# A change to a kernel

A Trainium2 kernel in raw Bass. Each change is traced through the code before it is run; then its result is given, and at the end why.

## The inputs

From the reference program:

~~~python
D_MODEL = 1024
BATCH = 1
SEQ = 256
DEPTH = 1
A_HEADS = 8
A_HEAD_DIM = 64
A_WIDTH = A_HEADS * A_HEAD_DIM
MOBA_BLOCK = 256
MOBA_TOPK = 3
MOBA_QCHUNK = 128
M_HEADS = 4
M_HEAD_DIM = 128
M_WIDTH = M_HEADS * M_HEAD_DIM
M_CONV = 4
M_CHUNK = 64
N_EXPERTS = 32
TOP_K = 4
D_FF = 1024
SWIGLU_LIMIT = 7.0
SWIGLU_ALPHA = 1.702
MOE_BLOCK = 256
ROPE_THETA = 10000.0
EPS = 1e-6
NEG = -1e30
IN_SIZES = (A_WIDTH, A_WIDTH, A_WIDTH, M_WIDTH, M_WIDTH, M_WIDTH, M_WIDTH, M_HEADS, M_HEADS, D_MODEL, D_MODEL)
IN_SPLITS = tuple(sum(IN_SIZES[:i + 1]) for i in range(len(IN_SIZES) - 1))
IN_COLS = sum(IN_SIZES)
kernel_name = 'hybrid_moba_mlstm_moe_block'
_drawn_inputs = setup_inputs
def setup_inputs(seed: int = 0) -> dict:
    key = jax.random.key(seed)
    ks = jax.random.split(key, 18)
    f32 = jnp.float32
    L = DEPTH
    def nrm(k, shape, scale):
        return jax.random.normal(k, shape, f32) * scale
    return {
        'x': nrm(ks[0], (BATCH, SEQ, D_MODEL), 1.0),
        'norm_mix_w': 1.0 + nrm(ks[1], (L, D_MODEL), 0.02),
        'w_in': nrm(ks[2], (L, D_MODEL, IN_COLS), D_MODEL ** -0.5),
        'm_conv_w': nrm(ks[3], (L, M_CONV, 2 * M_WIDTH), M_CONV ** -0.5),
        'm_conv_b': nrm(ks[4], (L, 2 * M_WIDTH), 0.01),
        'm_gate_bias': jnp.concatenate([nrm(ks[5], (L, M_HEADS), 0.1),
                                        3.0 + 3.0 * jax.random.uniform(ks[6], (L, M_HEADS), f32)], axis=-1),
        'm_head_norm_w': 1.0 + nrm(ks[7], (L, M_WIDTH), 0.02),
        'w_branch': nrm(ks[8], (L, A_WIDTH + M_WIDTH, D_MODEL), A_WIDTH ** -0.5),
        'w_out': nrm(ks[9], (L, D_MODEL, D_MODEL), D_MODEL ** -0.5),
        'norm_ffn_w': 1.0 + nrm(ks[10], (L, D_MODEL), 0.02),
        'w_router': nrm(ks[11], (L, D_MODEL, N_EXPERTS), D_MODEL ** -0.5),
        'b_router': nrm(ks[12], (L, N_EXPERTS), 0.01),
        'w_mlp1': nrm(ks[13], (L, N_EXPERTS, D_MODEL, 2 * D_FF), D_MODEL ** -0.5),
        'b_mlp1': nrm(ks[14], (L, N_EXPERTS, 2 * D_FF), 0.01),
        'w_mlp2': nrm(ks[15], (L, N_EXPERTS, D_FF, D_MODEL), D_FF ** -0.5),
        'b_mlp2': nrm(ks[16], (L, N_EXPERTS, D_MODEL), 0.01),
        'norm_final_w': 1.0 + nrm(ks[17], (D_MODEL,), 0.02),
    }
def setup_inputs(seed=0):
    import zlib
    import numpy as np
    out = dict(_drawn_inputs(seed))
    spreads = {}
    factors = {'m_conv_b': 3.531,
     'm_head_norm_w': 2.82,
     'b_mlp1': 8.0,
     'b_mlp2': 8.0,
     'norm_final_w': 2.869}
    for name, (base, spread) in spreads.items():
        noise = np.random.default_rng([zlib.crc32(name.encode()), seed]).standard_normal(out[name].shape)
        drawn = base * np.exp(spread * noise) if base else spread * noise
        out[name] = __import__('jax').numpy.asarray(drawn.astype(out[name].dtype))
    for name, factor in factors.items():
        out[name] = (out[name] * factor).astype(out[name].dtype)
    return out
~~~

## The kernel

This version passes the check below. Parts that the changes do not touch are left out, as marked.

~~~python
from contextlib import ExitStack
import numpy as np
import concourse.bass as bass
from concourse import mybir
F32 = mybir.dt.float32
I32 = mybir.dt.int32
ALU = mybir.AluOpType
ACT = mybir.ActivationFunctionType
AX = mybir.AxisListType.X
P = 128
S = 256
TT = S // P
D = 1024
KB = D // P
AH, ADH = 8, 64
MH, MDH = 4, 128
# ... lines 17 to 19 left out
E = 32
TOPK = 4
FF = 1024
C = 64
# ... lines 24 to 28 left out
N = 512
# ... lines 30 to 39 left out
ITEMS = E + S * TOPK // C
# ... lines 41 to 43 left out
K_MASK, K_MASKT, K_LOWER, K_ONES = 320, 448, 576, 704
K_IOTA, K_SEL, K_END = 832, 1088, 1600
# ... lines 46 to 64 left out
def build(nc, x, norm_mix_w, w_in, m_conv_w, m_conv_b, m_gate_bias, m_head_norm_w, w_branch, w_out,
          norm_ffn_w, w_router, b_router, w_mlp1, b_mlp1, w_mlp2, b_mlp2, norm_final_w, table, out):
    with ExitStack() as ctx:
        def sb(name, shape, dt=F32):
            return ctx.enter_context(nc.sbuf_tensor(name, shape, dt))
        def sem(name):
            return ctx.enter_context(nc.semaphore(name))
        ring = sb("ring", [P, RING, SLOT])
        cst = sb("cst", [P, K_END])
        xs = sb("xs", [P, TT, D])
        xn = sb("xn", [P, TT, D])
        xnT = sb("xnT", [P, KB, S])
        rows = sb("rows", [60, P])
        cols = sb("cols", [P, 60])
        gbias = sb("gbias", [MH, 2])
        wgate = sb("wgate", [P, KB, 2 * MH])
        wr = sb("wr", [P, KB, E])
        brt = sb("brt", [P, E])
# ... lines 83 to 88 stand in the diff
        vaug = sb("vaug", [P, TT, MH, MDH + 1])
        av = sb("av", [P, TT, AW])
        smo = sb("smo", [P, TT, MW])
        sga = sb("sga", [P, TT, D])
        sgm = sb("sgm", [P, TT, D])
        hm = sb("hm", [P, TT, MH, MDH])
        dn = sb("dn", [P, MH, 3, TT])
        hs = sb("hs", [P, 4, TT, MH])
        qk = sb("qk", [P, 2, TT, AW])
        rt = sb("rt", [P, 2, AW])
        am = sb("am", [P, AH, 4, TT])
        qkT = xn[:, :, :].rearrange("p a (b s) -> p (a b) s", s=S)
# ... lines 101 to 111 left out
        mgT = xnT
        lg = sb("lg", [P, TT, 6, E])
        mx8 = sb("mx8", [P, TT, 16])
        pos = sb("pos", [P, TT, E + 1])
        gate = sb("gate", [P, TT, E + 1])
        gateT = sb("gateT", [E, S])
        cnt = sb("cnt", [1, 5, E])
        first_item = sb("first_item", [1, E + 2], I32)
        item_expert = sb("item_expert", [1, ITEMS + 1], I32)
# ... lines 121 to 127 stand in the diff
        sig = moe2[:, 0:N]
        actT = moe2[:, N:2 * N].rearrange("p (j c) -> p j c", j=4)
        yw = moe2[:, 2 * N:3 * N]
        oneh = hm[:, :, 0, 0:C]
        gated = hm[:, :, 1, :]
        gatedT = smo[:, 0, 0:S]
        B = [ctx.enter_context(nc.psum_tensor(f"bank{i}", [P, N], F32)) for i in range(8)]
        s_wffn = sem("norm_ffn_w_in")
        s_x, s_cst, s_small, s_small2 = sem("x_in"), sem("constants_in"), sem("small_in"), sem("late_small_in")
        landed = [sem(f"slot{i}_landed") for i in range(RING)]
        slots_used = sem("slots_used")
        sumsq, meansq, root, rstd = sem("sumsq"), sem("meansq"), sem("root"), sem("rstd")
        xn_ready = sem("xn_ready")
        rows_turned, cols_ready = sem("rows_turned"), sem("cols_ready")
        xT_turned, xT_even, xT_odd = sem("xT_turned"), sem("xT_even"), sem("xT_odd")
        gates_done, grow, gexp = sem("gates_done"), sem("gate_rows"), sem("gate_exp")
        pads = sem("pads")
        taken = {n: sem(f"taken_{n}") for n in SLICES}
        conv, silu_sig, silu = sem("conv"), sem("silu_sigmoid"), sem("silu")
        mbc, gcols, gcols_act, diag, wexp = sem("m_broadcast"), sem("gate_cols"), sem("gate_cols_exp"), sem("diag"), sem("w_exp")
        mqk_done, wqk, mpv, mden, mh = sem("m_qk"), sem("w_times_qk"), sem("m_pv"), sem("m_den"), sem("m_h")
        hnorm, hroot, ym = sem("head_norm"), sem("head_root"), sem("y_m")
        rope = sem("rope")
        qkT_turned, qkT_ready = sem("qkT_turned"), sem("qkT_ready")
        scored, masked, smax, nsmax = sem("scored"), sem("masked"), sem("score_max"), sem("neg_max")
        probs, psum_r, pnorm = sem("probs"), sem("prob_recip"), sem("prob_normed")
        p_turned, pT_ready, apv, yaT_ready = sem("p_turned"), sem("pT_ready"), sem("a_pv"), sem("yaT_ready")
        ym_turned, ymT_ready = sem("ym_turned"), sem("ymT_ready")
        branched, gated_br, merged = sem("branched"), sem("gated_branch"), sem("merged")
        mg_turned, mgT_ready, mixed, resid = sem("merged_turned"), sem("mergedT_ready"), sem("mixed"), sem("resid")
        logits_done, router = sem("logits_done"), sem("router")
        rexp = sem("router_exp")
# ... lines 160 to 172 stand in the diff
        def wcol(i):
            return cols[:, i:i + 1]
        NORM_MIX, NORM_FFN, CONV_W, CONV_B, HEAD_W = 0, 8, 16, 48, 56
# ... lines 176 to 179 left out
        def wslice(n):
            return slab(2 * n, 2).rearrange("p a (k n) -> p (a k) n", n=N)
# ... lines 182 to 186 left out
        def _(sp):
            sp.dma_start(xs[:, :, :], x[0].rearrange("(t p) d -> p t d", p=P)).then_inc(s_x, 16)
            sp.dma_start(cst[:, :], table[:, :]).then_inc(s_cst, 16)
            sp.wait_ge(s_small, 16 * 8)
            for n, name in enumerate(SLICES):
                if 2 * n >= RING:
                    sp.wait_ge(slots_used, 2 * n + 2 - RING)
                src = w_in2[:, COL[name]:COL[name] + N].rearrange("(k p) n -> p k n", p=P)
# ... lines 195 to 213 left out
            sp.wait_ge(tabled, 1)
# ... lines 215 to 219 left out
        def _(pool):
# ... lines 221 to 224 left out
            pool.wait_ge(tabled, 1)
            with pool.Fori(1, E) as e:
                before = pool.value_load(first_item[0:1, bass.ds(e, 1)], min_val=1, max_val=ITEMS - 1)
                pool.wait_ge(b1_free, before)
                pool.dma_start(b1row, b_mlp1[0, bass.ds(e, 1), :]).then_inc(b1_in, 16)
        @block.scalar
        def _(act):
# ... lines 232 to 236 left out
            for g in range(2):
                act.dma_start(gbias[:, g:g + 1], m_gate_bias[0, g * MH:(g + 1) * MH].rearrange("(h a) -> h a", a=1))\
                   .then_inc(s_small, 16)
            act.dma_start(wgate[:, :, :], w_in2[:, O_MI:O_MI + 2 * MH].rearrange("(k p) n -> p k n", p=P))\
# ... lines 241 to 246 stand in the diff
            def take(name, outs, func=ACT.Copy):
                n = SLICES.index(name)
                act.wait_ge(slots_used, 2 * n + 2)
                for j in range(2):
                    src = B[2 * (n % 2) + j][:, :]
                    dst = outs(j)
# ... lines 253 to 258 stand in the diff
                act.wait_ge(xT_turned, k // 2 + 1)
                nc.scalar.activation(xnT[:, k, :], B[4 + k // 2][:, (k % 2) * S:(k % 2 + 1) * S], ACT.Copy,
                                     scale=wcol(NORM_MIX + k)).then_inc(xT_odd, 1)
            act.wait_ge(grow, 3)
            nc.scalar.activation(gr[:, 3, :], gr[:, 2, :], ACT.Exp, scale=-1.0).then_inc(gexp, 1)
            act.wait_ge(grow, 4)
            nc.scalar.activation(gr[:, 3, :], gr[:, 3, :], ACT.Ln).then_inc(gexp, 1)
# ... lines 266 to 274 left out
            nc.scalar.activation(gcol[:, 1, :, :], B[6][:, 8:16].rearrange("p (t h) -> p t h", t=TT), ACT.Exp)\
              .then_inc(gcols_act, 1)
            act.wait_ge(diag, 1)
            for h in range(MH):
                off = B[4 + h // 2][:, (h % 2) * S + P:(h % 2) * S + 2 * P]
                for b, (src, s0) in enumerate(((dg[:, 2 * h, :], 0), (off, 0), (dg[:, 2 * h + 1, :], 1))):
                    nc.scalar.activation(wm[:, h, b, :], src, ACT.Exp, bias=gcol[:, 0, s0, h:h + 1]).then_inc(wexp, 1)
# ... lines 282 to 284 left out
            nc.scalar.activation(hs[:, 2, :, :], hs[:, 1, :, :], ACT.Sqrt).then_inc(hroot, 1)
            def softmax(h):
# ... lines 287 to 289 left out
                for t in range(TT):
                    lo, hi = (0, P) if t == 0 else (P, 3 * P)
                    nc.scalar.activation(ps[:, h % 4, lo:hi], B[4 + h % 4][:, lo:hi], ACT.Exp,
                                         bias=am[:, h, 1, t:t + 1], scale=ADH ** -0.5,
                                         accum_out=am[:, h, 2, t:t + 1]).then_inc(probs, 1)
            for h in range(4):
                softmax(h)
            take("ga0", lambda j: sga[:, j, 0:N], ACT.Sigmoid)
            take("ga1", lambda j: sga[:, j, N:D], ACT.Sigmoid)
            act.wait_ge(rope, 2 * TT)
            act.dma_start(b2, b_mlp2[0]).then_inc(s_small2, 16)
            for h in range(4, AH):
                softmax(h)
            take("gm0", lambda j: sgm[:, j, 0:N], ACT.Sigmoid)
            take("gm1", lambda j: sgm[:, j, N:D], ACT.Sigmoid)
            act.wait_ge(ym, 3)
            act.dma_start(wffn, norm_ffn_w[0:1, :].broadcast_to([P, D])).then_inc(s_wffn, 16)
            act.wait_ge(apv, 4)
            act.dma_start(wfin, norm_final_w.rearrange("(a d) -> a d", a=1).broadcast_to([P, D]))\
               .then_inc(s_small2, 16)
            for t in range(TT):
                for b in range(2):
                    act.wait_ge(mg_turned, 2 * t + b + 1)
# ... lines 313 to 330 stand in the diff
                act.wait_ge(glu_ready, i + 1)
                nc.scalar.activation(sig, glu, ACT.Sigmoid, scale=ALPHA).then_inc(sig_ready, 1)
                take_xg(i + 2)
                act.wait_ge(turned_b, i + 1)
                nc.scalar.activation(actT[:, 2:4, :], B[4][:, 0:2 * P].rearrange("p (j c) -> p j c", j=2), ACT.Copy)\
# ... lines 336 to 341 stand in the diff
                act.dma_start(out[0, t * P:(t + 1) * P, :], xn[:, t, :]).then_inc(out_sem, 16)
        @block.tensor
        def _(pe):
            mm = nc.tensor.matmul
            def turn(i):
                pe.wait_ge(xn_ready, TT * (i + 1))
                for k in range(KB):
                    for t in range(TT):
                        last = nc.tensor.transpose(B[4 + k // 2][:, (k % 2) * S + t * P:(k % 2) * S + (t + 1) * P],
                                                   xn[:, t, k * P:(k + 1) * P], ident)
                    if k % 2:
                        last.then_inc(xT_turned, 1)
            def project(n):
# ... lines 355 to 363 stand in the diff
                    if n < 2:
                        for f in range(2):
                            for k in range(KB):
                                last = mm(bank[:, f * S:(f + 1) * S], w[:, k, (2 * j + f) * P:(2 * j + f + 1) * P],
                                          xnT[:, k, :], start=(k == 0), stop=(k == KB - 1))
                    else:
                        for k in range(KB):
                            last = mm(bank[:, :], xnT[:, k, j * P:(j + 1) * P], w[:, k, :],
                                      start=(k == 0), stop=(k == KB - 1))
                last.then_inc(slots_used, 2)
            pe.wait_ge(s_cst, 16)
            pe.wait_ge(s_small, 16 * 8)
            nc.tensor.transpose(B[0][:, 0:60], rows[:, :], ident[0:60, 0:60]).then_inc(rows_turned, 1)
            turn(0)
# ... lines 378 to 389 stand in the diff
                mm(B[4 + h // 2][:, (h % 2) * S:(h % 2 + 1) * S], cst[0:MH, K_SEL + P * h:K_SEL + P * (h + 1)],
                   gr[:, 6, :], start=True, stop=True).then_inc(mbc, 1)
            for g, row in enumerate((5, 7)):
                for t in range(TT):
                    last = nc.tensor.transpose(B[6][:, 8 * g + MH * t:8 * g + MH * (t + 1)],
                                               gr[:, row, t * P:(t + 1) * P], ident[0:MH, 0:MH])
            last.then_inc(mbc, 1)
            project(2)
            project(3)
            pe.wait_ge(silu, 2 * MH)
            for h in range(MH):
# ... lines 401 to 403 left out
                mm(B[4 + h][:, 0:S], mqk[:, MH + h, 0:P], mqk[:, h, :], start=True, stop=True)
                mm(B[4 + h][:, S:S + P], mqk[:, MH + h, P:S], mqk[:, h, P:S], start=True, stop=True)\
                    .then_inc(mqk_done, 1)
            project(4)
            pe.wait_ge(taken["mv"], 2)
            for h in range(MH):
# ... lines 410 to 413 left out
                mm(o[:, S:S + MDH + 1], wm[:, h, 2, :], vaug[:, 1, h, :], start=False, stop=True).then_inc(mpv, 1)
# ... lines 415 to 424 left out
            def scores(h):
# ... lines 426 to 431 left out
                mm(o[:, P:3 * P], q[:, P:S], k[:, :], start=True, stop=True).then_inc(scored, 1)
# ... lines 433 to 509 left out
            for c in range(2 * TT):
                t, n = c // 2, c % 2
                pe.wait_ge(mgT_ready, 2 * (t + 1))
                for k in range(KB):
                    last = mm(B[c][:, :], mgT[:, k, t * P:(t + 1) * P], wblock(Q_OUT, k)[:, n * N:(n + 1) * N],
                              start=(k == 0), stop=(k == KB - 1))
# ... lines 516 to 520 left out
            pe.wait_ge(s_small2, 16 * 4)
            pe.wait_ge(xT_even, 6)
            pe.wait_ge(xT_odd, 6)
            for t in range(TT):
                for k in range(KB):
# ... lines 526 to 532 stand in the diff
            mm(B[5][0:1, 0:E], ones[:, 0:1], sel[1], start=False, stop=True).then_inc(counted, 1)
# ... lines 534 to 578 stand in the diff
                        last = mm(B[4 + u][g * C:(g + 1) * C, :], ones[0:1, 0:C],
# ... lines 580 to 597 stand in the diff
                                               actv[:, j * P:(j + 1) * P], ident)
                    if j == 1:
                        last.then_inc(turned_a, 1)
                last.then_inc(turned_b, 1)
                for j in range(4):
# ... lines 603 to 609 stand in the diff
                    for h in range(2):
                        for g in range(2):
                            last = mm(B[7][g * C:(g + 1) * C, :], actT[:, j, h * C:(h + 1) * C],
# ... lines 613 to 634 stand in the diff
            dve.wait_ge(rows_turned, 1)
            v.tensor_copy(cols[:, :], B[0][:, 0:60]).then_inc(cols_ready, 1)
            dve.wait_ge(cols_ready, 1)
            for k in (0, 1, 4, 5):
                dve.wait_ge(xT_turned, k // 2 + 1)
                v.tensor_scalar(xnT[:, k, :], B[4 + k // 2][:, (k % 2) * S:(k % 2 + 1) * S], wcol(NORM_MIX + k),
# ... lines 641 to 647 stand in the diff
            dve.wait_ge(gexp, 1)
            v.tensor_scalar(gr[:, 3, :], gr[:, 3, :], 1.0, None, ALU.add).then_inc(grow, 1)
            dve.wait_ge(gexp, 2)
            v.scalar_tensor_tensor(out=gr[:, 4, :], in0=gr[:, 1, :], scalar=0.0, in1=gr[:, 3, :],
                                   op0=ALU.min, op1=ALU.subtract).then_inc(grow, 1)
            dve.wait_ge(grow, 5)
            v.tensor_tensor_scan(gr[:, 2, :], gr[:, 4, :], gr[:, 4, :], 0.0, ALU.add, ALU.bypass).then_inc(grow, 1)
            dve.wait_ge(grow, 6)
            v.tensor_tensor(gr[:, 5, :], gr[:, 0, :], gr[:, 2, :], ALU.subtract).then_inc(grow, 1)
            dve.wait_ge(grow, 7)
            v.tensor_tensor_scan(gr[:, 4, :], gr[:, 5, :], gr[:, 5, :], 0.0, ALU.max, ALU.bypass).then_inc(grow, 1)
            dve.wait_ge(grow, 8)
            v.tensor_scalar(gr[:, 6, :], gr[:, 4, :], -1.0, None, ALU.mult).then_inc(grow, 1)
            v.scalar_tensor_tensor(out=gr[:, 7, :], in0=gr[:, 2, :], scalar=-1.0, in1=gr[:, 4, :],
                                   op0=ALU.mult, op1=ALU.subtract).then_inc(grow, 1)
            def convolve(g):
                dve.wait_ge(taken["mk" if g else "mq"], 2)
                for j in range(CONV - 1, -1, -1):
                    for b in range(MH * g, MH * (g + 1)):
# ... lines 667 to 670 left out
                        else:
                            dve.wait_ge(conv, MH * CONV * g + MH * (CONV - 2 - j) + (b - MH * g) + 1)
                            v.scalar_tensor_tensor(out=mqk[:, b, :], in0=pre[:, b, j:j + S], scalar=w,
                                                   in1=mqk[:, b, :], op0=ALU.mult, op1=ALU.add).then_inc(conv, 1)
            def silu_mul(g):
                dve.wait_ge(silu_sig, g + 1)
                for b in range(MH * g, MH * (g + 1)):
                    v.scalar_tensor_tensor(out=mqk[:, b, :], in0=mqk[:, b, :], scalar=MDH ** -0.5 if g else 1.0,
                                           in1=sg[:, b, :], op0=ALU.mult, op1=ALU.mult).then_inc(silu, 1)
            def rotate(g):
# ... lines 681 to 683 left out
                for t in range(TT):
# ... lines 685 to 690 left out
                    v.tensor_tensor(a, src, cos, ALU.mult).then_inc(rope_step, 1)
                    v.tensor_tensor(b[:, :, 32:64], src[:, :, 0:32], sin, ALU.mult).then_inc(rope_step, 1)
                    v.tensor_tensor(b[:, :, 0:32], src[:, :, 32:64], sin, ALU.mult).then_inc(taken[name], 1)
# ... lines 694 to 696 left out
                    v.tensor_tensor(o[:, :, 32:64], a[:, :, 32:64], b[:, :, 32:64], ALU.add).then_inc(rope_step, 1)
                    dve.wait_ge(rope_step, 4 * (TT * g + t) + 4)
                    dve.sem_inc(rope, 1)
# ... lines 700 to 713 left out
            dve.sem_inc(diag, 1)
            rotate(0)
            for h in range(MH):
# ... lines 717 to 719 left out
                v.tensor_tensor(w, B[4 + h][:, 0:3 * P], w, ALU.mult).then_inc(wqk, 1)
            rotate(1)
            dve.wait_ge(gcols_act, 1)
            for h in range(MH):
# ... lines 724 to 726 left out
                v.tensor_scalar(dn[:, h, 2, :], den, -1.0, None, ALU.mult).then_inc(mden, 1)
# ... lines 728 to 732 left out
                v.reciprocal(dn[:, h, 1, :], dn[:, h, 0, :]).then_inc(mden, 1)
# ... lines 734 to 741 left out
            v.tensor_tensor(hsq, hall, hall, ALU.mult).then_inc(hnorm, 1)
            dve.wait_ge(hnorm, 1)
            v.tensor_reduce(hs[:, 0, :, :].rearrange("p t h -> p (t h)"), hsq.rearrange("p (a d) -> p a d", a=8),
                            AX, ALU.add).then_inc(hnorm, 1)
            dve.wait_ge(hnorm, 2)
            v.tensor_scalar(hs[:, 1, :, :], hs[:, 0, :, :], 1.0 / MDH, EPS, ALU.mult, ALU.add).then_inc(hnorm, 1)
# ... lines 748 to 752 left out
            v.reciprocal(hs[:, 3, :, :], hs[:, 2, :, :]).then_inc(ym, 1)
            dve.wait_ge(ym, 1)
            v.tensor_tensor(h8, h8, hs[:, 3, :, :].rearrange("p t h -> p (t h)").unsqueeze(2).broadcast_to([P, 8, MDH]),
                            ALU.mult).then_inc(ym, 1)
            dve.wait_ge(ym, 2)
            dve.wait_ge(taken["mo"], 2)
            v.tensor_tensor(hall, hall, smo[:, :, :].rearrange("p t n -> p (t n)"), ALU.mult).then_inc(ym, 1)
            mask = cst[:, K_MASK:K_MASK + P]
            def head_max(h):
                dve.wait_ge(scored, h + 1)
                o = B[4 + h % 4]
                for t in range(TT):
                    d = o[:, 2 * P * t:2 * P * t + P]
                    v.tensor_tensor(d, d, mask, ALU.add).then_inc(masked, 1)
                dve.wait_ge(masked, 2 * h + 2)
                for t in range(TT):
                    lo, hi = (0, P) if t == 0 else (P, 3 * P)
                    v.tensor_reduce(am[:, h, 0, t:t + 1], o[:, lo:hi], AX, ALU.max).then_inc(smax, 1)
                dve.wait_ge(smax, 2 * h + 2)
                v.tensor_scalar(am[:, h, 1, :], am[:, h, 0, :], -ADH ** -0.5, None, ALU.mult).then_inc(nsmax, 1)
            def head_norm(h):
                dve.wait_ge(probs, 2 * h + 2)
                v.reciprocal(am[:, h, 3, :], am[:, h, 2, :]).then_inc(psum_r, 1)
# ... lines 776 to 797 left out
            for b in range(MH):
                dve.wait_ge(ym_turned, b // 2 + 1)
                v.tensor_scalar(ymT[:, b, :], B[4 + b // 2 * 2 + 1][:, (b % 2) * S:(b % 2 + 1) * S], wcol(HEAD_W + b),
                                None, ALU.mult).then_inc(ymT_ready, 1)
            dve.wait_ge(taken["gm1"], 2)
            for c in range(2 * TT):
# ... lines 804 to 808 left out
                cut = slice(n * N, (n + 1) * N)
                v.tensor_tensor(sga[:, t, cut], B[2 - 2 * (c % 2)][:, :], sga[:, t, cut], ALU.mult).then_inc(gated_br, 1)
                v.tensor_tensor(sgm[:, t, cut], B[2 - 2 * (c % 2) + 1][:, :], sgm[:, t, cut], ALU.mult).then_inc(gated_br, 1)
                dve.wait_ge(gated_br, 2 * c + 2)
                v.tensor_tensor(mg[:, t, cut], sga[:, t, cut], sgm[:, t, cut], ALU.add).then_inc(merged, 1)
            for c in range(2 * TT):
                t, n = c // 2, c % 2
                cut = slice(n * N, (n + 1) * N)
                if c < 2 * TT - 1:
                    dve.wait_ge(mixed, c + 1)
# ... lines 819 to 827 stand in the diff
                v.scalar_tensor_tensor(out=xn[:, t, :], in0=xs[:, t, :], scalar=st[:, 6 + t:7 + t], in1=wffn,
                                       op0=ALU.mult, op1=ALU.mult).then_inc(xn_ready, 1)
            for b in (0, 2):
                dve.wait_ge(xT_turned, 4 + b + 1)
# ... lines 832 to 884 stand in the diff
                v.scalar_tensor_tensor(out=pos[:, t, 0:E], in0=B[6][:, t * E:(t + 1) * E], scalar=1.0,
                                       in1=lg[:, t, 1, :], op0=ALU.add, op1=ALU.mult).then_inc(pos_step, 1)
            dve.wait_ge(pos_step, 2)
            v.tensor_scalar(pos[:, :, 0:E], pos[:, :, 0:E], -1.0, None, ALU.add).then_inc(pos_ready, 1)
            v.memset(pos[:, :, E:E + 1], -1.0).then_inc(pos_ready, 1)
            v.memset(gate[:, :, E:E + 1], 0.0).then_inc(pos_ready, 1)
            dve.wait_ge(gate_turned, 1)
            v.tensor_copy(gateT[:, :], B[7][0:E, 0:S]).then_inc(gateT_ready, 1)
            dve.wait_ge(pos_ready, 3)
            dve.wait_ge(gateT_ready, 1)
            dve.sem_inc(pos_ready, 1)
# ... lines 896 to 919 stand in the diff
                v.tensor_scalar(glu, B[4][:, :], LIMIT, None, ALU.min).then_inc(glu_ready, 1)
                v.tensor_scalar(lin, B[5][:, :], LIMIT, -LIMIT, ALU.min, ALU.max).then_inc(lin_ready, 1)
                dve.wait_ge(glu_ready, i + 1)
                dve.wait_ge(lin_ready, i + 1)
                v.scalar_tensor_tensor(out=lin, in0=lin, scalar=1.0, in1=glu, op0=ALU.add, op1=ALU.mult)\
                 .then_inc(glin, 1)
                dve.wait_ge(glin, i + 1)
                dve.wait_ge(sig_ready, i + 1)
# ... lines 928 to 941 stand in the diff
                                       op0=ALU.mult, op1=ALU.mult).then_inc(normed, 1)
_INS = ["x", "norm_mix_w", "w_in", "m_conv_w", "m_conv_b", "m_gate_bias", "m_head_norm_w", "w_branch", "w_out",
        "norm_ffn_w", "w_router", "b_router", "w_mlp1", "b_mlp1", "w_mlp2", "b_mlp2", "norm_final_w"]
# ... lines 945 to 960 left out
~~~

## The check

Each version is built for the chip and then run in the instruction-level simulator with its race detector on. The run must end, and the outputs must be finite and agree with the reference within bounds. A version can fail by a data race, a semaphore race, a deadlock, NaN or inf, wrong values, a read of memory that it has not written, or a refusal by the build. The simulator fills memory that was never written with NaN and refuses most reads of bytes that still belong to an earlier tile.

## Change 1, to the kernel above

~~~diff
--- before.py
+++ after.py
@@ -83,6 +83,7 @@
         st = sb("st", [P, 16])
         pre = sb("pre", [P, 2 * MH, S + 3])
         mqk = sb("mqk", [P, 2 * MH, S])
+        warm = sb("warm", [1, 1])
         gr = sb("gr", [MH, 8, S])
         gcol = sb("gcol", [P, 2, TT, MH])
         wm = sb("wm", [P, MH, 3, P])
@@ -121,7 +122,8 @@
         item_sum = sb("item_sum", [1, ITEMS + 1])
         moe = sga[:, :, :].rearrange("p t n -> p (t n)")
         moe2 = sgm[:, :, :].rearrange("p t n -> p (t n)")
-        xgT = moe[:, 0:N].rearrange("p (k s) -> p k s", k=KB)
+        xgT = moe[:, 0:N].rearrange("p (j g s) -> p j g s", j=4, g=2)
+        xg = moe2[:, 3 * N:4 * N]
         glu = moe[:, N:2 * N]
         lin = moe[:, 2 * N:3 * N]
         actv = moe[:, 3 * N:4 * N]
@@ -160,13 +162,15 @@
         ranked, pos_ready, counted, tabled = sem("ranked"), sem("pos_ready"), sem("counted"), sem("tabled")
         gate_turned, gateT_ready = sem("gate_turned"), sem("gateT_ready")
         b1_in, b1_free = sem("b1_in"), sem("b1_free")
-        onehot, gath, xg_ready = sem("onehot"), sem("gathered"), sem("xg_ready")
+        onehot, gath, xg_out, xg_turned, xg_ready = (sem("onehot"), sem("gathered"), sem("xg_out"), sem("xg_turned"),
+                                                      sem("xg_ready"))
         gated_ready, gt_turned, gT_ready = sem("gated_ready"), sem("gates_turned"), sem("gatedT_ready")
         glu_ready, lin_ready, sig_ready, act_ready = sem("glu_ready"), sem("lin_ready"), sem("sigmoid_ready"), sem("act_ready")
         turned_a, turned_b, actT_a, actT_b = sem("act_turned_a"), sem("act_turned_b"), sem("actT_a_ready"), sem("actT_b_ready")
         yw_ready, scat, normed = sem("y_ready"), sem("scattered"), sem("normed")
         rope_step, diag_half, router_step = sem("rope_step"), sem("diag_half"), sem("router_step")
         count_step, pos_step, glin = sem("count_step"), sem("pos_step"), sem("glu_times_lin")
+        warmed, neg_top, chosen, gates_ready = sem("warmed"), sem("neg_top"), sem("chosen"), sem("gates_ready")
         out_sem = sem("out_stored")
         ident = cst[:, K_ID:K_ID + P]
         ones = cst[:, K_ONES:K_ONES + P]
@@ -241,6 +245,14 @@
                .then_inc(s_small, 16)
             act.dma_start(wr[:, :, :], w_router[0].rearrange("(k p) n -> p k n", p=P)).then_inc(s_small2, 16)
             act.dma_start(brt[:, :], b_router[0:1, :].broadcast_to([P, E])).then_inc(s_small2, 16)
+            def preload(func):
+                nc.scalar.activation(warm[:, :], cst[0:1, K_ONES:K_ONES + 1], func).then_inc(warmed, 1)
+            def squares(i):
+                for t in range(TT):
+                    if i:
+                        act.wait_ge(resid, 2 * TT * (i - 1) + 2 * (t + 1))
+                    nc.scalar.activation(xn[:, t, :], xs[:, t, :], ACT.Square, accum_out=st[:, t:t + 1])\
+                      .then_inc(sumsq, 1)
             def norm_root(i):
                 act.wait_ge(meansq, i + 1)
                 nc.scalar.activation(st[:, 4:6], st[:, 2:4], ACT.Sqrt).then_inc(root, 1)
@@ -253,6 +265,8 @@
                     if len(dst.shape) == 3:
                         src = src.rearrange("p (a b) -> p a b", a=dst.shape[1])
                     nc.scalar.activation(dst, src, func).then_inc(taken[name], 1)
+            act.wait_ge(s_x, 16)
+            squares(0)
             norm_root(0)
             act.wait_ge(cols_ready, 1)
             for k in (2, 3, 6, 7):
@@ -313,18 +327,20 @@
                     src = B[4 + 2 * t + b][:, :].rearrange("p (k s) -> p k s", k=4)
                     nc.scalar.activation(mgT[:, 4 * b:4 * b + 4, t * P:(t + 1) * P], src, ACT.Copy)\
                       .then_inc(mgT_ready, 1)
+            preload(ACT.Sqrt)
+            squares(1)
             norm_root(1)
             for b in (1, 3):
                 act.wait_ge(xT_turned, 4 + b + 1)
                 nc.scalar.activation(xnT[:, 2 * b:2 * b + 2, :], B[4 + b][:, :].rearrange("p (k s) -> p k s", k=2),
                                      ACT.Copy).then_inc(xT_odd, 1)
-            act.wait_ge(router, 4)
+            preload(ACT.Exp)
+            act.wait_ge(neg_top, 1)
             for t in range(TT):
                 nc.scalar.activation(lg[:, t, 2, :], lg[:, t, 0, :], ACT.Exp, bias=mx8[:, t, 8:9]).then_inc(rexp, 1)
             def take_xg(ready):
                 act.wait_ge(gath, ready)
-                nc.scalar.activation(xgT, B[6][:, :].rearrange("p (k s) -> p k s", k=KB), ACT.Copy)\
-                  .then_inc(xg_ready, 1)
+                nc.scalar.activation(xg, B[6][:, :], ACT.Copy).then_inc(xg_out, 1)
             take_xg(1)
             items = act.value_load(first_item[0:1, E:E + 1], min_val=1, max_val=ITEMS - 1)
             with act.Fori(0, items) as i:
@@ -336,6 +352,8 @@
                   .then_inc(actT_b, 1)
                 act.wait_ge(slots_used, i * PER_EXPERT + (Q_MOE + PER_EXPERT))
                 nc.scalar.activation(yw, B[7][:, :], ACT.Copy).then_inc(yw_ready, 1)
+            preload(ACT.Sqrt)
+            squares(2)
             norm_root(2)
             for t in range(TT):
                 act.wait_ge(normed, t + 1)
@@ -355,9 +373,7 @@
                 name = SLICES[n]
                 w = wslice(n)
                 pe.wait_ge(landed[slot_of(2 * n)], 16 * (loads_before(2 * n) + 1))
-                if n < 2:
-                    pe.wait_ge(grow, 2)
-                else:
+                if n >= 2:
                     pe.wait_ge(taken[SLICES[n - 2]], 2)
                 for j in range(2):
                     bank = B[2 * (n % 2) + j]
@@ -378,12 +394,12 @@
             pe.wait_ge(cols_ready, 1)
             pe.wait_ge(xT_even, 4)
             pe.wait_ge(xT_odd, 4)
+            project(0)
             for g in range(2):
                 for k in range(KB):
-                    last = mm(B[g][0:MH, 0:S], wgate[:, k, g * MH:(g + 1) * MH], xnT[:, k, :],
+                    last = mm(B[4 + g][0:MH, 0:S], wgate[:, k, g * MH:(g + 1) * MH], xnT[:, k, :],
                               start=(k == 0), stop=(k == KB - 1))
                 last.then_inc(gates_done, 1)
-            project(0)
             project(1)
             pe.wait_ge(grow, 10)
             for h in range(MH):
@@ -526,7 +542,7 @@
                     last = mm(B[4][:, t * E:(t + 1) * E], xnT[:, k, t * P:(t + 1) * P], wr[:, k, :],
                               start=(k == 0), stop=(k == KB - 1))
             last.then_inc(logits_done, 1)
-            pe.wait_ge(router, 8)
+            pe.wait_ge(chosen, 1)
             sel = [lg[:, t, 1, :] for t in range(TT)]
             lower = cst[:, K_LOWER:K_LOWER + P]
             mm(B[5][0:1, 0:E], ones[:, 0:1], sel[0], start=True, stop=False)
@@ -534,45 +550,45 @@
             mm(B[6][:, 0:E], lower, sel[0], start=True, stop=True)
             mm(B[6][:, E:2 * E], lower, sel[1], start=True, stop=False)
             mm(B[6][:, E:2 * E], ones, sel[0], start=False, stop=True).then_inc(ranked, 1)
-            pe.wait_ge(router, 14)
+            pe.wait_ge(gates_ready, 1)
             for t in range(TT):
                 last = nc.tensor.transpose(B[7][0:E, t * P:(t + 1) * P], gate[:, t, 0:E], ident)
             last.then_inc(gate_turned, 1)
+            pe.wait_ge(tabled, 1)
+            pe.wait_ge(pos_ready, 4)
+            def gather(ready):
+                pe.wait_ge(onehot, ready)
+                for t in range(TT):
+                    for g in range(2):
+                        last = mm(B[6][g * C:(g + 1) * C, :], oneh[:, t, :], xn[:, t, g * N:(g + 1) * N],
+                                  start=(t == 0), stop=(t == TT - 1), skip_group_check=True)
+                last.then_inc(gath, 1)
+            def turn_rows(ready):
+                pe.wait_ge(xg_out, ready)
+                for j in range(4):
+                    last = nc.tensor.transpose(B[6][:, j * P:(j + 1) * P], xg[:, j * P:(j + 1) * P], ident)
+                last.then_inc(xg_turned, 1)
+            def scatter():
+                for t in range(TT):
+                    for g in range(2):
+                        for c in range(2):
+                            o = c * C
+                            last = mm(B[2 * t + g][o:o + C, :], gatedT[g * C:(g + 1) * C, t * P + o:t * P + o + C],
+                                      yw[g * C:(g + 1) * C, :], start=False, stop=False, skip_group_check=True)
+                last.then_inc(scat, 1)
+            gather(2)
+            pe.wait_ge(s_small2, 16 * 4)
             pe.wait_ge(gateT_ready, 1)
-            pe.wait_ge(resid, 2 * TT)
             for t in range(TT):
                 for g in range(2):
                     mm(B[2 * t + g][:, :], gateT[:, t * P:(t + 1) * P], b2[:, g * N:(g + 1) * N],
                        start=True, stop=False, skip_group_check=True)
-            pe.wait_ge(tabled, 1)
-            pe.wait_ge(pos_ready, 4)
-            def gather(bank_free, ready):
-                pe.wait_ge(gT_ready, bank_free)
-                pe.wait_ge(onehot, ready)
-                for k in range(KB):
-                    for t in range(TT):
-                        last = mm(B[6][:, k * C:(k + 1) * C], xn[:, t, k * P:(k + 1) * P], oneh[:, t, :],
-                                  start=(t == 0), stop=(t == TT - 1))
-                last.then_inc(gath, 1)
-            def turn_gates(bank_free, ready):
-                pe.wait_ge(xg_ready, bank_free)
-                pe.wait_ge(gated_ready, ready)
-                for t in range(TT):
-                    last = nc.tensor.transpose(B[6][:, t * P:(t + 1) * P], gated[:, t, :], ident)
-                last.then_inc(gt_turned, 1)
-            def scatter(ready):
-                pe.wait_ge(yw_ready, ready)
-                pe.wait_ge(gT_ready, ready)
-                for t in range(TT):
-                    for g in range(2):
-                        last = mm(B[2 * t + g][:, :], gatedT[g * C:(g + 1) * C, t * P:(t + 1) * P],
-                                  yw[g * C:(g + 1) * C, :], start=False, stop=False, skip_group_check=True)
-                last.then_inc(scat, 1)
-            gather(1, 2)
-            turn_gates(1, 2)
+            turn_rows(1)
+            pe.sem_inc(gt_turned, 1)
             items = pe.value_load(first_item[0:1, E:E + 1], min_val=1, max_val=ITEMS - 1)
             with pe.Fori(0, items) as i:
                 e = pe.value_load(item_expert[0:1, bass.ds(i, 1)], min_val=0, max_val=E - 1)
+                pe.wait_ge(gT_ready, i + 1)
                 pe.wait_ge(b1_in, 16 * e + 16)
                 for u in range(2):
                     for g in range(2):
@@ -580,18 +596,20 @@
                                   b1row[0:1, u * FF + g * N:u * FF + (g + 1) * N], start=True, stop=False,
                                   skip_group_check=True)
                 last.then_inc(b1_free, 1)
-                scatter(i + 1)
                 pe.wait_ge(xg_ready, i + 1)
                 for k in range(KB):
                     q = slot_of(Q_MOE + k)
+                    if k == 1:
+                        pe.wait_ge(yw_ready, i + 1)
                     pe.wait_ge(landed[q], e * 16 + 16 * (loads_before(Q_MOE + k) + 1))
                     for u in range(2):
                         for g in range(2):
-                            last = mm(B[4 + u][g * C:(g + 1) * C, :], xgT[:, k, :],
+                            last = mm(B[4 + u][g * C:(g + 1) * C, :], xgT[:, k % 4, k // 4, :],
                                       ring[:, q, u * FF + g * N:u * FF + (g + 1) * N],
                                       start=False, stop=(k == KB - 1), skip_group_check=True)
                     last.then_inc(slots_used, 1)
-                gather(i + 2, 2 * i + 4)
+                scatter()
+                gather(2 * i + 4)
                 pe.wait_ge(act_ready, i + 1)
                 for j in range(4):
                     last = nc.tensor.transpose(B[7 if j < 2 else 4][:, (j % 2) * P:(j % 2 + 1) * P],
@@ -603,7 +621,11 @@
                     if j == 0:
                         pe.wait_ge(actT_a, i + 1)
                     if j == 2:
-                        turn_gates(i + 2, 2 * i + 4)
+                        turn_rows(i + 2)
+                        pe.wait_ge(gated_ready, 2 * i + 2)
+                        for t in range(TT):
+                            last = nc.tensor.transpose(B[5][:, t * P:(t + 1) * P], gated[:, t, :], ident)
+                        last.then_inc(gt_turned, 1)
                         pe.wait_ge(actT_b, i + 1)
                     q = slot_of(Q_MOE + KB + j)
                     pe.wait_ge(landed[q], e * 16 + 16 * (loads_before(Q_MOE + KB + j) + 1))
@@ -613,22 +635,20 @@
                                       ring[:, q, h * D + g * N:h * D + (g + 1) * N],
                                       start=(j == 0 and h == 0), stop=(j == 3 and h == 1), skip_group_check=True)
                     last.then_inc(slots_used, 1)
-            scatter(items + 1)
+            pe.wait_ge(gT_ready, items + 1)
+            pe.wait_ge(yw_ready, items + 1)
+            pe.wait_ge(gateT_ready, 1)
+            scatter()
         @block.vector
         def _(dve):
             v = nc.vector
-            def norm(i, t_from=0):
+            def norm(i):
                 dve.wait_ge(sumsq, TT * (i + 1))
                 v.tensor_scalar(st[:, 2:4], st[:, 0:2], 1.0 / D, EPS, ALU.mult, ALU.add).then_inc(meansq, 1)
                 dve.wait_ge(root, i + 1)
                 v.reciprocal(st[:, 6:8], st[:, 4:6]).then_inc(rstd, 1)
                 dve.wait_ge(rstd, i + 1)
-            def squares(t):
-                v.tensor_tensor_reduce(xn[:, t, :], xs[:, t, :], xs[:, t, :], 1.0, 0.0, ALU.mult, ALU.add,
-                                       st[:, t:t + 1]).then_inc(sumsq, 1)
             dve.wait_ge(s_x, 16)
-            for t in range(TT):
-                squares(t)
             norm(0)
             for t in range(TT):
                 v.tensor_scalar(xn[:, t, :], xs[:, t, :], st[:, 6 + t:7 + t], None, ALU.mult).then_inc(xn_ready, 1)
@@ -641,7 +661,7 @@
                                 None, ALU.mult).then_inc(xT_even, 1)
             dve.wait_ge(gates_done, 2)
             for g in range(2):
-                v.tensor_scalar(gr[:, g, :], B[g][0:MH, 0:S], gbias[:, g:g + 1], None, ALU.add).then_inc(grow, 1)
+                v.tensor_scalar(gr[:, g, :], B[4 + g][0:MH, 0:S], gbias[:, g:g + 1], None, ALU.add).then_inc(grow, 1)
             dve.wait_ge(grow, 2)
             v.scalar_tensor_tensor(out=gr[:, 2, :], in0=gr[:, 1, :], scalar=-1.0, in1=gr[:, 1, :],
                                    op0=ALU.mult, op1=ALU.max).then_inc(grow, 1)
@@ -819,9 +839,6 @@
                 else:
                     dve.wait_ge(slots_used, Q_MOE)
                 v.tensor_tensor(xs[:, t, cut], B[c][:, :], xs[:, t, cut], ALU.add).then_inc(resid, 1)
-                if n:
-                    dve.wait_ge(resid, c + 1)
-                    squares(t)
             norm(1)
             dve.wait_ge(s_wffn, 16)
             for t in range(TT):
@@ -832,53 +849,51 @@
                 v.tensor_copy(xnT[:, 2 * b:2 * b + 2, :], B[4 + b][:, :].rearrange("p (k s) -> p k s", k=2))\
                  .then_inc(xT_even, 1)
             dve.wait_ge(s_small2, 16 * 4)
-            for t in range(TT):
-                dve.wait_ge(logits_done, 1)
-                v.tensor_tensor(lg[:, t, 0, :], B[4][:, t * E:(t + 1) * E], brt[:, :], ALU.add).then_inc(router_step, 1)
-                dve.wait_ge(router_step, 3 * t + 1)
+            dve.wait_ge(logits_done, 1)
+            v.tensor_tensor(lg[:, :, 0, :], B[4][:, 0:TT * E].rearrange("p (t e) -> p t e", t=TT),
+                            brt[:, :].unsqueeze(1).broadcast_to([P, TT, E]), ALU.add).then_inc(router_step, 1)
+            dve.wait_ge(router_step, 1)
+            for t in range(TT):
                 v.max(out=mx8[:, t, 0:8], in_=lg[:, t, 0, :]).then_inc(router_step, 1)
-                dve.wait_ge(router_step, 3 * t + 2)
-                v.tensor_scalar(mx8[:, t, 8:9], mx8[:, t, 0:1], -1.0, None, ALU.mult).then_inc(router, 1)
-                v.tensor_scalar(mx8[:, t, TOPK:8], mx8[:, t, TOPK:8], 0.0, 3.0e38, ALU.mult, ALU.add)\
-                 .then_inc(router_step, 1)
-                dve.wait_ge(router_step, 3 * t + 3)
+            dve.wait_ge(router_step, 3)
+            v.memset(mx8[:, :, TOPK:8], 3.0e38).then_inc(router_step, 1)
+            v.tensor_scalar(mx8[:, :, 8:9], mx8[:, :, 0:1], -1.0, None, ALU.mult).then_inc(neg_top, 1)
+            dve.wait_ge(router_step, 4)
+            for t in range(TT):
                 v.match_replace(out=lg[:, t, 3, :], in_to_replace=mx8[:, t, 0:8], in_values=lg[:, t, 0, :],
-                                imm_value=-3.0e38).then_inc(router, 1)
-            dve.wait_ge(router, 4)
-            for t in range(TT):
-                v.tensor_tensor(lg[:, t, 1, :], lg[:, t, 0, :], lg[:, t, 3, :], ALU.not_equal).then_inc(router, 1)
-            dve.wait_ge(router, 6)
+                                imm_value=-3.0e38).then_inc(router_step, 1)
+            dve.wait_ge(router_step, 6)
+            v.tensor_tensor(lg[:, :, 1, :], lg[:, :, 0, :], lg[:, :, 3, :], ALU.not_equal).then_inc(chosen, 1)
+            dve.wait_ge(chosen, 1)
             dve.wait_ge(rexp, 2)
-            for t in range(TT):
-                v.tensor_tensor_reduce(lg[:, t, 4, :], lg[:, t, 2, :], lg[:, t, 1, :], 1.0, 0.0, ALU.mult, ALU.add,
-                                       mx8[:, t, 9:10]).then_inc(router, 1)
-            dve.wait_ge(router, 8)
-            for t in range(TT):
-                v.reciprocal(mx8[:, t, 10:11], mx8[:, t, 9:10]).then_inc(router, 1)
-            dve.wait_ge(router, 10)
-            for t in range(TT):
-                v.tensor_scalar(gate[:, t, 0:E], lg[:, t, 4, :], mx8[:, t, 10:11], None, ALU.mult).then_inc(router, 1)
+            v.tensor_tensor(lg[:, :, 4, :], lg[:, :, 2, :], lg[:, :, 1, :], ALU.mult).then_inc(router, 1)
+            dve.wait_ge(router, 1)
+            v.tensor_reduce(mx8[:, :, 9:10].rearrange("p t a -> p (t a)"), lg[:, :, 4, :], AX, ALU.add).then_inc(router, 1)
+            dve.wait_ge(router, 2)
+            v.reciprocal(mx8[:, :, 10:11], mx8[:, :, 9:10]).then_inc(router, 1)
+            dve.wait_ge(router, 3)
+            v.tensor_tensor(gate[:, :, 0:E], lg[:, :, 4, :], mx8[:, :, 10:11].broadcast_to([P, TT, E]), ALU.mult)\
+             .then_inc(gates_ready, 1)
             dve.wait_ge(counted, 1)
-            v.tensor_scalar(cnt[:, 0, :], B[5][0:1, 0:E], C + 0.5, 1.0, ALU.is_gt, ALU.add).then_inc(router, 1)
-            v.tensor_scalar(cnt[:, 1, :], B[5][0:1, 0:E], 2 * C + 0.5, None, ALU.is_gt).then_inc(router, 1)
-            dve.wait_ge(router, 14)
+            v.tensor_scalar(cnt[:, 0, :], B[5][0:1, 0:E], C + 0.5, 1.0, ALU.is_gt, ALU.add).then_inc(count_step, 1)
+            v.tensor_scalar(cnt[:, 1, :], B[5][0:1, 0:E], 2 * C + 0.5, None, ALU.is_gt).then_inc(count_step, 1)
             v.tensor_scalar(cnt[:, 2, :], B[5][0:1, 0:E], 3 * C + 0.5, None, ALU.is_gt).then_inc(count_step, 1)
             v.tensor_tensor(cnt[:, 0, :], cnt[:, 0, :], cnt[:, 1, :], ALU.add).then_inc(count_step, 1)
-            dve.wait_ge(count_step, 2)
+            dve.wait_ge(count_step, 4)
             v.tensor_tensor(cnt[:, 0, :], cnt[:, 0, :], cnt[:, 2, :], ALU.add).then_inc(count_step, 1)
-            dve.wait_ge(count_step, 3)
+            dve.wait_ge(count_step, 5)
             v.tensor_tensor_scan(cnt[:, 3, :], cnt[:, 0, :], cnt[:, 0, :], 0.0, ALU.add, ALU.bypass).then_inc(count_step, 1)
             v.memset(first_item[:, 0:1], 0).then_inc(count_step, 1)
-            dve.wait_ge(count_step, 5)
+            dve.wait_ge(count_step, 7)
             v.tensor_copy(first_item[:, 1:E + 1], cnt[:, 3, :]).then_inc(count_step, 1)
             v.tensor_scalar(first_item[:, E + 1:E + 2], cnt[:, 3, E - 1:E], 1.0, None, ALU.add).then_inc(count_step, 1)
             spread = moe2[0:1, 0:ITEMS * E].rearrange("p (i e) -> p i e", e=E)
             v.tensor_tensor(spread, cnt[:, 3, :].unsqueeze(1).broadcast_to([1, ITEMS, E]),
                             cst[0:1, K_IOTA:K_IOTA + ITEMS].unsqueeze(2).broadcast_to([1, ITEMS, E]), ALU.is_le)\
              .then_inc(count_step, 1)
-            dve.wait_ge(count_step, 8)
+            dve.wait_ge(count_step, 10)
             v.tensor_reduce(item_sum[:, 0:ITEMS], spread, AX, ALU.add).then_inc(count_step, 1)
-            dve.wait_ge(count_step, 9)
+            dve.wait_ge(count_step, 11)
             v.tensor_copy(item_expert[:, 0:ITEMS], item_sum[:, 0:ITEMS]).then_inc(tabled, 1)
             dve.wait_ge(ranked, 1)
             for t in range(TT):
@@ -896,24 +911,29 @@
             dve.wait_ge(tabled, 1)
             v.memset(gatedT, 0.0).then_inc(gT_ready, 1)
             v.memset(yw, 0.0).then_inc(yw_ready, 1)
-            def one_hots(e, i):
+            def place(e, i):
                 after = dve.value_load(first_item[0:1, bass.ds(e + 1, 1)], min_val=1, max_val=ITEMS)
                 r = nc.s_assert_within(after - 1 - i, 0, NR - 1, skip_runtime_bounds_check_because=
                                        "an expert has 1 to NR tiles, by the sum that made the table")
-                places = cst[:, bass.ds(r * C + K_IOTA, C)]
-                for t in range(TT):
-                    v.tensor_scalar(oneh[:, t, :], places, pos[:, t, bass.ds(e, 1)], None, ALU.is_equal)\
-                     .then_inc(onehot, 1)
-                for t in range(TT):
-                    v.tensor_scalar(gated[:, t, :].rearrange("p (g s) -> p g s", g=2),
-                                    places.unsqueeze(1).broadcast_to([P, 2, C]), pos[:, t, bass.ds(e, 1)],
-                                    gate[:, t, bass.ds(e, 1)], ALU.is_equal, ALU.mult).then_inc(gated_ready, 1)
+                return cst[:, bass.ds(r * C + K_IOTA, C)], [pos[:, t, bass.ds(e, 1)] for t in range(TT)]
+            def one_hots(e, i):
+                places, at = place(e, i)
+                for t in range(TT):
+                    v.tensor_scalar(oneh[:, t, :], places, at[t], None, ALU.is_equal).then_inc(onehot, 1)
+            def take_xgT(ready):
+                dve.wait_ge(xg_turned, ready)
+                v.tensor_copy(xgT, B[6][:, :].rearrange("p (j g s) -> p j g s", j=4, g=2)).then_inc(xg_ready, 1)
             one_hots(dve.value_load(item_expert[0:1, 0:1], min_val=0, max_val=E), 0)
+            take_xgT(1)
             items = dve.value_load(first_item[0:1, E:E + 1], min_val=1, max_val=ITEMS - 1)
             with dve.Fori(0, items) as i:
+                e = dve.value_load(item_expert[0:1, bass.ds(i, 1)], min_val=0, max_val=E)
+                places, at = place(e, i)
                 dve.wait_ge(gt_turned, i + 1)
-                dve.wait_ge(scat, i + 1)
-                v.tensor_copy(gatedT, B[6][:, 0:S]).then_inc(gT_ready, 1)
+                for t in range(TT):
+                    v.tensor_scalar(gated[:, t, :].rearrange("p (g s) -> p g s", g=2),
+                                    places.unsqueeze(1).broadcast_to([P, 2, C]), at[t],
+                                    gate[:, t, bass.ds(e, 1)], ALU.is_equal, ALU.mult).then_inc(gated_ready, 1)
                 dve.wait_ge(gath, i + 1)
                 one_hots(dve.value_load(item_expert[0:1, bass.ds(i + 1, 1)], min_val=0, max_val=E), i + 1)
                 dve.wait_ge(slots_used, i * PER_EXPERT + (Q_MOE + KB))
@@ -928,14 +948,14 @@
                 v.tensor_tensor(actv, lin, sig, ALU.mult).then_inc(act_ready, 1)
                 dve.wait_ge(turned_a, i + 1)
                 v.tensor_copy(actT[:, 0:2, :], B[7][:, 0:2 * P].rearrange("p (j c) -> p j c", j=2)).then_inc(actT_a, 1)
+                take_xgT(i + 2)
+                dve.wait_ge(gt_turned, i + 2)
+                v.tensor_copy(gatedT, B[5][:, 0:S]).then_inc(gT_ready, 1)
             dve.wait_ge(scat, items + 1)
             for c in range(2 * TT):
                 t, n = c // 2, c % 2
                 cut = slice(n * N, (n + 1) * N)
                 v.tensor_tensor(xs[:, t, cut], B[c][:, :], xs[:, t, cut], ALU.add).then_inc(resid, 1)
-                if n:
-                    dve.wait_ge(resid, 2 * TT + c + 1)
-                    squares(t)
             norm(2)
             for t in range(TT):
                 v.scalar_tensor_tensor(out=xn[:, t, :], in0=xs[:, t, :], scalar=st[:, 6 + t:7 + t], in1=wfin,
~~~

### Trace

1. Hunks in order.
 - `warm` [1,1] is added, written by ScalarE.
 - `xgT` is reshaped (j,g,s) over `moe[:, 0:N]`; `xg` is new at `moe2[:, 3N:4N]`.
 - New semaphores: `xg_out`, `xg_turned`, `warmed`, `neg_top`, `chosen`, `gates_ready`.
 - ScalarE gains `preload` and `squares`, which write `xn`, `st` and `sumsq`; `take_xg` now writes `xg`.
 - TensorE: the gate matmuls move to banks 4 and 5, after `project(0)`, and the `grow` wait is dropped.
 - TensorE: router waits become `chosen` and `gates_ready`; gather, row turning, gate turning (bank 5) and scatter are reordered.
 - VectorE: `squares` is removed, the router is batched, and count instructions move from `router` to `count_step`. `dve.wait_ge(router, 14)` goes, and the later count thresholds change.
 - VectorE: the loop adds `place` and `take_xgT`; `gated` is built at the loop head, and `gatedT` comes from bank 5.

2. Squares on ScalarE. `squares(0)` waits `s_x` 16 and raises `sumsq` to 2; `norm(0)` waits 2, and VectorE rewrites `xn` only after that. `squares(1)` waits `resid` 2, then 4; `squares(2)` waits 6, then 8. VectorE raises `resid` once per half row, so both halves of `xs[:, t, :]` are done each time. Does `squares(2)` overwrite `xn` under a gather? `resid` 6 follows `dve.wait_ge(scat, items + 1)`, and the last scatter follows the last gather in TensorE's ordered matmuls. No overlap. `norm(2)` sees `sumsq` 6.

3. `preload` reads `cst[0:1, K_ONES:...]`. The first call comes after ScalarE's `cols_ready` wait, which descends from TensorE's `s_cst` wait, so the table has landed. `warm` is only written, always by ScalarE, and between those writes ScalarE waits `meansq` 2 and then `gath` 1, which follow the `sumsq` 4 and `rexp` 2 it raised after the earlier write.

4. Gate matmuls. Banks 4 and 5 held transposes; `xT_even` 4 and `xT_odd` 4 are waited first. VectorE reads `B[4 + g]` after `gates_done` 2. The next writers of these banks wait `grow` 10, past both reads. `project(0)` uses banks 0 and 1, and bank 0's earlier reader is covered by `cols_ready`. `project(1)` uses banks 2 and 3. The dropped `grow` 2 wait is no longer needed.

5. Router counts. The bias add makes `router_step` 1; two `max` make 3; memset makes 4; two `match_replace` make 6. Each reader waits 1, 3, 4 or 6. `neg_top` is raised by the instruction that writes `mx8[:, :, 8:9]`, which ScalarE takes as bias. `chosen` is raised by the `not_equal` that writes both `sel` tiles. The sum, reciprocal and gate product wait `router` 1, 2, 3; TensorE's transpose of `gate` waits `gates_ready`. The `[P, TT, 1]` broadcast matches `[P, TT, E]`. The reduce output groups a stepped dim of 2 with a dim of 1, a plain two-element step of 16; how the builder groups it is not shown.

6. Count table, where the `router` 14 wait stood. The instructions now read, in order:
 - `v.tensor_scalar(cnt[:, 0, :], B[5]...)`, `count_step` 1.
 - `v.tensor_scalar(cnt[:, 1, :], B[5]...)`, `count_step` 2.
 - `v.tensor_scalar(cnt[:, 2, :], B[5]...)`, `count_step` 3.
 - `v.tensor_tensor(cnt[:, 0, :], cnt[:, 0, :], cnt[:, 1, :], ALU.add)`, `count_step` 4.
 - `dve.wait_ge(count_step, 4)`.

 What orders the fourth instruction after the first two? Before the change, the first two raised `router` to 13 and 14, and `dve.wait_ge(router, 14)` stood before the add. That wait was exactly their completion. Now the last wait before the add is `dve.wait_ge(counted, 1)`, which concerns TensorE. The first wait on `count_step` comes after the add.

7. Is queue order enough? The Trainium skill (VectorE: DVE Perf Modes) states that the DRAIN does not make a same-engine read-after-write safe, and that a semaphore is what compilers require. It also says that one intervening operation removed the stale read on the chip, and here the `cnt[:, 2, :]` instruction does stand between. That measurement lowers the chance of a wrong value, but it records no ordering. The same kernel waits at greater distance: `convolve` waits for `conv` at the count of the instruction four places earlier before reading `mqk[:, b, :]` back. So no increment-and-wait pair orders the reads of `cnt` rows 0 and 1, nor the in-place rewrite of row 0, after their writers. The suspicion stays open as an unordered access pair.

8. The later counts: second add 5, scan 6, memset 7, copy 8, scalar 9, spread 10, reduce 11. The waits 5, 7, 10, 11 agree with these. Only the pair in step 6 lost its wait.

9. Bias of the output banks. The removed `resid` 4 wait protected banks 0 to 3. `gateT_ready` is raised by VectorE after its four residual reads, on a FIFO queue, so it still covers them.

10. Loop, trip 0. `gather(2)` needs `onehot` 2 from the pre-loop call, and bank 6's position reads are closed by `pos_ready` 4. ScalarE copies to `xg` (`xg_out` 1); `turn_rows(1)` refills bank 6; VectorE copies `xgT` (`xg_ready` 1). `pe.sem_inc(gt_turned, 1)` lets VectorE build `gated` at `gt_turned` 1. The `gT_ready` and `yw_ready` memsets give 1 each, so trip 0's `gT_ready` 1 and `yw_ready` 1 pass. `spread` covers 48·32 = 1536 = 3N columns, clear of `xg`.

11. Any cycle? In trip 0 VectorE makes `onehot` 4 after `gath` 1; TensorE reaches `gather(4)` after the eight matmul rounds. ScalarE takes `xg` at `gath` 2 and `turn_rows(2)` follows at j == 2. VectorE supplies `actT_a` first, then waits `xg_turned` 2 and `gt_turned` 2, both issued before TensorE's `actT_b` wait, which ScalarE serves. A middle trip i shifts each value by one, and the last ends at `gT_ready` and `yw_ready` items + 1. No cycle appears.

12. Bank reuse. Bank 5 takes the gate transposes after `act_ready` i + 1, past the `lin` read; the next bias matmul waits `gT_ready` i + 2, past the copy out. Bank 6's gather follows `xg_ready` i + 1. Bank 7's next transpose follows `yw_ready` i + 2 at k == 1. In `scatter`, row tile g always writes bank 2t + g, so two row tiles do not meet in one bank there.

13. Layout. Bank 6 row g·64 + s holds features g·512 onward; transposed block j gives feature g·512 + j·128 + p. `xgT[:, k % 4, k // 4, :]` selects j = k % 4 and g = k // 4, the correct weight block.

14. Weighing. The reordered loop holds together, and the reduce's grouping is a small build risk. The one definite loss is in step 6: `cnt` rows 0 and 1 are read by VectorE with no wait on their producers. The pair is unordered on every run, so the race detector is expected to report it, at the count table before the expert loop. The intervening instruction leaves some doubt. Forecast: a data race.

Verdict before the run: it fails with a data race (chance of passing: 14 in 100).

### Result

The version failed with a data race.

~~~text
RaceCondition: Single-core race (core 0)
READ(cnt) without proper synchronization with prior op WRITE(cnt) which is DVE instruction #235, but this READ is only synchronized with DVE instructions through #233.
Prior Instruction I-1650 : DVE TensorScalarPtr wait:S[counted]>=1 out=[dt.float32@cnt_set:[[160, 1], [1, 32]]] in=[dt.float32@bank5_set:[[512, 1], [1, 32]], 64.5, 1] op0=AluOpType.is_gt reverse0=False op1=AluOpType.add reverse1=False apply_transpose=False is_tensor_scalar_addr=False is_scalar_tensor_tensor=False is_tensor_tensor_scan=False negate_second_output=False  update:S[count_step]++1
Current Instruction I-1653 : DVE TensorTensor out=[dt.float32@cnt_set:[[160, 1], [1, 32]]] in=[dt.float32@cnt_set:[[160, 1], [1, 32]], dt.float32@cnt_set+32:[[160, 1], [1, 32]]] op=AluOpType.add  update:S[count_step]++1
~~~

## Trying a fix

Step 6 found this: I-1650, DVE #235, is the `is_gt` writer of `cnt` row 0; I-1653 is the add reading rows 0 and 1, covered only through #233. A repair must wait on `count_step` for the three preceding increments before that add.

~~~diff
--- before.py
+++ after.py
@@ -879,4 +879,5 @@
             v.tensor_scalar(cnt[:, 1, :], B[5][0:1, 0:E], 2 * C + 0.5, None, ALU.is_gt).then_inc(count_step, 1)
             v.tensor_scalar(cnt[:, 2, :], B[5][0:1, 0:E], 3 * C + 0.5, None, ALU.is_gt).then_inc(count_step, 1)
+            dve.wait_ge(count_step, 3)
             v.tensor_tensor(cnt[:, 0, :], cnt[:, 0, :], cnt[:, 1, :], ALU.add).then_inc(count_step, 1)
             dve.wait_ge(count_step, 4)
~~~

The three comparisons raise `count_step` to 3 and need only `counted`, so the new wait ends, orders both row writes before the add and leaves the later thresholds 4, 5, 7, 10 and 11 unchanged. It uses no space and adds no semaphore. The remaining risk is a second fault that the race hid, in the reordered expert loop or in the regrouped router views; the printed counts there agree, so a pass is likely. Chance of passing: 83 in 100.

The patched version passed the check.

The pass confirms that the missing wait was the reported fault and that none it hid fails the check; the patched version was not run on a chip. The patch cures it and keeps the rest of the change. The cause's "must wait on `count_step` for the three preceding increments" is too strong: the add reads rows 0 and 1, so a wait for 2 placed before the row 2 comparison would order it too.

## Why change 1 failed

The printed message decides the case: the writer is DVE instruction #235 and the READ is synchronized only through #233; the Trainium skill's page on VectorE says that the DRAIN does not make a same-engine read-after-write safe. Before the change, `dve.wait_ge(router, 14)` protected these lines, as both writers raised `router`. On the chip the effect is unclear: the page found that one intervening operation removed the stale read, and here the row 1 writer has one between and the row 0 writer two.

The trace in hindsight. The forecast was right, for the right cause. Step 6 decided it by listing the increments and finding the first `count_step` wait after the add; step 7 kept it open by refusing to let queue order stand for completion.

Step 11 is wrong in "shifts each value by one": `onehot` and `gated_ready` rise by two a trip, as `gather(2 * i + 4)` and the wait for `2 * i + 2` show; the finding of no cycle stands.

Step 5 left open the grouping of the reduce output; the patched version keeps that line and passed, which settles that the build accepts it.

To carry over. When a change moves increments from one semaphore to another or deletes a wait, list each access that the old wait ordered and find what still orders it after the earlier access, even when both run on the Vector engine.
